# A change to a kernel

A Trainium2 kernel in Tile. Each change is traced through the code before it is run; then its result is given, and at the end why.

## The inputs

From the reference program:

~~~python
D_MODEL = 1024
BATCH = 1
SEQ = 1024
DEPTH = 1
DEC_BATCH = 1
DEC_SEQ = 64
PAST_LEN = 1024
CHUNK = 64
Q_BLOCK = 128
HEAD_DIM = 64
DIFF_HEADS = 4
SB_HEADS = 8
DIFF_WIDTH = DIFF_HEADS * 2 * HEAD_DIM
SB_WIDTH = SB_HEADS * HEAD_DIM
MIX_WIDTH = DIFF_WIDTH + SB_WIDTH
IN_WIDTH = 3 * MIX_WIDTH
D_FF = 4 * D_MODEL
EPS = 1e-6
NEG = -1e30
kernel_name = 'hymba_diff_stickbreaking_streaming_step'
_drawn_inputs = setup_inputs
def setup_inputs(seed: int = 0) -> dict:
    key = jax.random.key(seed)
    ks = jax.random.split(key, 24)
    f32 = jnp.float32
    nrm = lambda k, shape, s: jax.random.normal(k, shape, f32) * s
    gain = lambda k, shape: 1.0 + 0.1 * jax.random.normal(k, shape, f32)
    return {
        'x_prompt': nrm(ks[0], (BATCH, SEQ, D_MODEL), 1.0),
        'x_sample': nrm(ks[1], (DEC_BATCH, DEC_SEQ, D_MODEL), 1.0),
        'c_prompt': nrm(ks[2], (BATCH, D_MODEL), 1.0),
        'c_sample': nrm(ks[3], (DEC_BATCH, D_MODEL), 1.0),
        'cache_diff_k': nrm(ks[4], (DEPTH, DEC_BATCH, PAST_LEN, DIFF_HEADS, 2 * HEAD_DIM), 1.0),
        'cache_diff_v': nrm(ks[5], (DEPTH, DEC_BATCH, PAST_LEN, DIFF_HEADS, 2 * HEAD_DIM), 1.0),
        'cache_sb_k': nrm(ks[6], (DEPTH, DEC_BATCH, PAST_LEN, SB_HEADS, HEAD_DIM), 1.0),
        'cache_sb_v': nrm(ks[7], (DEPTH, DEC_BATCH, PAST_LEN, SB_HEADS, HEAD_DIM), 1.0),
        'w_ada': nrm(ks[8], (DEPTH, D_MODEL, 6 * D_MODEL), 0.2 * D_MODEL ** -0.5),
        'b_ada': nrm(ks[9], (DEPTH, 6 * D_MODEL), 0.02),
        'g_pre_mix': gain(ks[10], (DEPTH, D_MODEL)),
        'g_post_mix': gain(ks[11], (DEPTH, D_MODEL)),
        'w_in': nrm(ks[12], (DEPTH, D_MODEL, IN_WIDTH), D_MODEL ** -0.5),
        'lambda_q1': nrm(ks[13], (DEPTH, HEAD_DIM), 0.1),
        'lambda_k1': nrm(ks[14], (DEPTH, HEAD_DIM), 0.1),
        'lambda_q2': nrm(ks[15], (DEPTH, HEAD_DIM), 0.1),
        'lambda_k2': nrm(ks[16], (DEPTH, HEAD_DIM), 0.1),
        'diff_subln_g': gain(ks[17], (DEPTH, 2 * HEAD_DIM)),
        'w_out': nrm(ks[18], (DEPTH, MIX_WIDTH, D_MODEL), MIX_WIDTH ** -0.5),
        'g_pre_ffn': gain(ks[19], (DEPTH, D_MODEL)),
        'g_post_ffn': gain(ks[20], (DEPTH, D_MODEL)),
        'w_up': nrm(ks[21], (DEPTH, D_MODEL, D_FF), D_MODEL ** -0.5),
        'w_down': nrm(ks[22], (DEPTH, D_FF, D_MODEL), D_FF ** -0.5),
    }
def setup_inputs(seed=0):
    import zlib
    import numpy as np
    out = dict(_drawn_inputs(seed))
    spreads = {}
    factors = {'cache_sb_k': 8.0,
     'cache_sb_v': 5.734,
     'g_post_mix': 4.371,
     'lambda_q1': 8.0,
     'lambda_k1': 8.0,
     'lambda_q2': 8.0,
     'lambda_k2': 8.0,
     'diff_subln_g': 5.767,
     'g_pre_ffn': 3.845,
     'g_post_ffn': 4.733}
    for name, (base, spread) in spreads.items():
        noise = np.random.default_rng([zlib.crc32(name.encode()), seed]).standard_normal(out[name].shape)
        drawn = base * np.exp(spread * noise) if base else spread * noise
        out[name] = __import__('jax').numpy.asarray(drawn.astype(out[name].dtype))
    for name, factor in factors.items():
        out[name] = (out[name] * factor).astype(out[name].dtype)
    return out
~~~

## The kernel

This version passes the check below. Parts that the changes do not touch are left out, as marked.

~~~python
from contextlib import ExitStack
import numpy as np
import concourse.bass as bass
import concourse.tile as tile
from concourse import mybir
from concourse.masks import make_identity
F32 = mybir.dt.float32
F32R = mybir.dt.float32r
BF16 = mybir.dt.bfloat16
AF = mybir.ActivationFunctionType
ALU = mybir.AluOpType
P = 128
D = 1024
KT = D // P
TP = 1024
TS = 64
PAST = 1024
DFF = 4096
EPS = 1e-6
LAM_INIT = 0.2
BIG = 1e30
GRP = ((0, 384), (384, 384), (768, 320))
NTT = 9
def fr(ap):
    return ap.bitcast(F32)
def build(tc, I, O):
    nc = tc.nc
    ctx = ExitStack()
    sb = ctx.enter_context(tc.tile_pool(name="sb", bufs=1))
    pp = ctx.enter_context(tc.tile_pool(name="pp", bufs=2, space=bass.MemoryType.PSUM))
    dr = ctx.enter_context(tc.tile_pool(name="dr", bufs=1, space=bass.MemoryType.DRAM))
    at = tc.tile_pool(name="at", bufs=1)
    atp = at.__enter__()
    BUFS = dict(h=6, w=6, raw=3, qk=10, v=2, s=11)
    def big(name, tag, shape, dt=F32R):
        return sb.tile(shape, dt, tag=tag, name=name, bufs=BUFS[tag])
    def small(shape, name, tag, dt=F32, bufs=2):
        return sb.tile(shape, dt, tag=tag, name=name, bufs=bufs)
    def brief(shape, name, tag, dt=F32, bufs=2):
        return atp.tile(shape, dt, tag=tag, name=name, bufs=bufs)
    def bank(name, tag):
        return pp.tile([P, 512], F32, tag=tag, name=name)
    load = nc.sync.dma_start
    mm = nc.tensor.matmul
    def split(src, hi, lo, eh=None, el=None):
        (eh or nc.scalar.copy)(hi, src)
        (el or nc.vector).tensor_tensor(lo, src, fr(hi), ALU.subtract)
    def halves(name, n=2):
        return [big(f"{name}_{i}", "s", [P, 512], F32) for i in range(n)]
    ident = sb.tile([P, P], F32, name="ident")
    make_identity(nc, ident)
    mhalf = sb.tile([P, 1], F32, name="mhalf")
    nc.vector.memset(mhalf, -0.5)
    zero = brief([P, P], "zero", "od")
    nc.vector.memset(zero, 0.0)
    def rstd(ss, rows, name, add=EPS, inv=1.0 / D):
        r = small([P, 1], name, "rs", bufs=4)
        nc.gpsimd.tensor_scalar(r[:rows], ss, inv, add, ALU.mult, ALU.add)
        nc.gpsimd.tensor_tensor(r[:rows], r[:rows], mhalf[:rows], ALU.pow)
        return r
    def sumsq(srcs, rows, name, scratch):
        ss = small([P, 2], name, "ss", bufs=4)
        for i, (a, jk) in enumerate(zip(srcs, scratch)):
            nc.scalar.activation(jk[:rows, : a.shape[-1]], a, AF.Square, accum_out=ss[:rows, i : i + 1])
        if len(srcs) == 2:
            nc.gpsimd.tensor_tensor(ss[:rows, 0:1], ss[:rows, 0:1], ss[:rows, 1:2], ALU.add)
        return ss[:rows, 0:1]
    x_p = I["x_prompt"].rearrange("b t d -> (b t) d")
    x_s = I["x_sample"].rearrange("b t d -> (b t) d")
    def x_rows(m):
        return (x_p[m * P : (m + 1) * P, :], P) if m < 8 else (x_s, TS)
    def load_halves(tiles, src, rows):
        for i, t in enumerate(tiles):
            load(t[:rows], src[:, 512 * i : 512 * i + 512])
    def group_tiles(name):
        return [[big(f"{name}{c}{g}", "h", [P, KT, 384]) for c in "hl"] for g in range(3)]
    cs = brief([33, P], "cs", "mx", bufs=1)
    colT = sb.tile([P, 33], F32, name="colT")
    load(cs[0:8], I["g_pre_mix"].rearrange("o (k p) -> (o k) p", p=P))
# ... lines 80 to 83 left out
    sel = sb.tile([5, 2], F32, name="sel")
    load(sel, I["sel"])
    def norm_rows(xs, rows, name):
        xn = halves("xn" + name)
        r = rstd(sumsq([x[:rows] for x in xs], rows, "ss" + name, xn), rows, "rs" + name)
        for x, y in zip(xs, xn):
            nc.scalar.activation(y[:rows], x[:rows], AF.Copy, scale=r[:rows])
        return xn
    def rows_T(xn, rows, name, evac):
        for half in range(2):
            ps = bank(f"pt{name}{half}", "tr")
            for i in range(4):
                nc.tensor.transpose(ps[:, i * P : i * P + rows], xn[half][:rows, i * P : (i + 1) * P], ident[:rows, :rows])
            evac(half, ps.rearrange("p (k c) -> p k c", k=4)[:, :, :rows])
    def norm_inplace(m):
        src, rows = x_rows(m)
        if m < 3:
            xs = halves(f"x{m}")
            load_halves(xs, src, rows)
        else:
            x = big(f"x{m}", "qk" if m < 8 else "v", [P, 1024], F32)
            load(x[:rows], src)
            xs = [x[:, :512], x[:, 512:]]
        jk = [small([P, 512], f"jk{m}{i}", "ah") for i in range(2)]
        r = rstd(sumsq([x[:rows] for x in xs], rows, f"ssa{m}", jk), rows, f"rsa{m}")
        for x in xs:
            nc.gpsimd.tensor_scalar(x[:rows], x[:rows], r[:rows], None, ALU.mult)
        return xs
    xn = [norm_inplace(m) for m in range(3)]
    ps = bank("pcol", "pj")
    nc.tensor.transpose(ps[:, :33], cs, ident[:33, :33])
    nc.vector.tensor_copy(colT, ps[:, :33])
    gsub = sb.tile([P, 1], F32, name="gsub")
    nc.vector.tensor_scalar(gsub, colT[:, 16:17], 1.0 - LAM_INIT, None, ALU.mult)
    sc = sb.tile([P, KT, 2], F32, name="sc")
    cv = colT[:, 17:33].rearrange("p (j k) -> p k j", j=2)
    nc.scalar.activation(sc, cv, AF.Sigmoid)
    nc.vector.tensor_tensor(sc, sc, cv, ALU.mult)
    sc4 = sb.tile([P, KT, 4], F32R, name="sc4")
    nc.scalar.copy(sc4[:, :, 0:2], sc)
    nc.vector.tensor_tensor(sc4[:, :, 2:4], sc, fr(sc4[:, :, 0:2]), ALU.subtract)
    lam4 = small([P, 4, 64], "lam4", "ah")
    for i, n in enumerate(("lambda_q1", "lambda_k1", "lambda_q2", "lambda_k2")):
        load(lam4[:, i, :], I[n][0].partition_broadcast(P))
    nlam = sb.tile([P, 1], F32, name="nlam")
    lsum = sb.tile([P, 2], F32, name="lsum")
    for i in range(2):
        nc.vector.tensor_tensor(lam4[:, 2 * i, :], lam4[:, 2 * i, :], lam4[:, 2 * i + 1, :], ALU.mult)
        nc.scalar.activation(lam4[:, 2 * i + 1, :], lam4[:, 2 * i, :], AF.Copy, accum_out=lsum[:, i : i + 1])
    nc.scalar.activation(lsum, lsum, AF.Exp)
    nc.vector.tensor_tensor(nlam, lsum[:, 1:2], lsum[:, 0:1], ALU.subtract)
    nc.vector.tensor_scalar(nlam, nlam, -LAM_INIT, None, ALU.add)
    sgn = sb.tile([P, 1], F32, name="sgn")
    nc.vector.memset(sgn, 1.0)
    nc.vector.tensor_copy(sgn[64:128], nlam[64:128])
    gD = dr.tile([4, 5, 512], F32, name="gD")
    w_ada = I["w_ada"][0].rearrange("(k p) n -> p k n", p=P)
    def ada_rows(c0, exact, name):
        R = small([5, 512], "R" + name, "al")
        ps = bank("pa" + name, "pj")
        if exact:
            nc.vector.memset(R, 0.0)
        load(R[4:5, :], I["b_ada"][:, c0 : c0 + 512])
        for q in range(4):
            raw = big(f"ar{name}{q}", "qk" if exact else "raw", [P, 2, 512], F32)
            load(raw, w_ada[:, 2 * q : 2 * q + 2, c0 : c0 + 512])
            if exact:
                for i in range(2):
                    k = 2 * q + i
                    mm(ps[0:2, :], lhsT=sc[:, k, :], rhs=raw[:, i, :], start=(k == 0), stop=(k == 7))
            else:
                hi, lo = big(f"ah{name}{q}", "w", [P, 2, 512]), big(f"al{name}{q}", "w", [P, 2, 512])
                split(raw, hi, lo)
                for i in range(2):
                    k = 2 * q + i
                    mm(ps[0:4, :], lhsT=sc4[:, k, :], rhs=hi[:, i, :], start=(k == 0), stop=False)
                    mm(ps[0:4, :], lhsT=sc4[:, k, :], rhs=lo[:, i, :], start=False, stop=(k == 7))
                    yield 0.43
        nc.vector.tensor_copy(R[0 : 2 if exact else 4], ps[0 : 2 if exact else 4])
        return R
    def ada_cols(R, name):
        ps = bank("pc" + name, "pj")
        for i in range(4):
            mm(ps[:, 2 * i : 2 * i + 2], lhsT=R[:, i * P : (i + 1) * P], rhs=sel[:, 0:2], start=True, stop=True)
        return ps[:, 0:8].rearrange("p (k j) -> p k j", j=2)
    def modulation(first, exact, gcol, name):
        A = sb.tile([P, KT, 2], F32, name="A" + name)
        B = sb.tile([P, KT, 2], F32, name="B" + name)
        def gen():
            for half in range(2):
                ks = slice(4 * half, 4 * half + 4)
                R = yield from ada_rows(first + 512 * half, exact, f"{name}s{half}")
                nc.vector.tensor_copy(B[:, ks, :], ada_cols(R, f"{name}s{half}"))
                R = yield from ada_rows(first + D + 512 * half, exact, f"{name}g{half}")
                gb = colT[:, gcol + 4 * half : gcol + 4 * half + 4].unsqueeze(2).broadcast_to([P, 4, 2])
                nc.vector.scalar_tensor_tensor(A[:, ks, :], ada_cols(R, f"{name}g{half}"), 1.0, gb, ALU.add, ALU.mult)
        return A, B, gen()
    def gate_rows(first, name, slot):
        for half in range(2):
            R = yield from ada_rows(first + 512 * half, False, f"{name}{half}")
            load(gD[2 * slot + half], R)
    def gate(gpost, name, slot, tag):
        GG = big("G" + name, tag, [P, 2, 1024], F32)
        for j, rows in ((0, P), (1, TS)):
            load(GG[:rows, j], gpost[0].partition_broadcast(rows))
        for half in range(2):
            R = small([5, 512], f"RG{name}{half}", "al")
            load(R, gD[2 * slot + half])
            cols = slice(512 * half, 512 * half + 512)
            for j, rows in ((0, P), (1, TS)):
                ps = bank(f"pg{name}{half}{rows}", "pj")
                mm(ps[:rows, :], lhsT=sel[:, j : j + 1].broadcast_to([5, rows]), rhs=R, start=True, stop=True)
                nc.vector.tensor_tensor(GG[:rows, j, cols], ps[:rows, :], GG[:rows, j, cols], ALU.mult)
        return GG
    A1, B1, g_ = modulation(0, True, 0, "m1")
    for _ in g_:
        pass
    def split_T(xt, dst, m, rows):
        g, off = m // 3, (m % 3) * P
        for i, x in enumerate(xt):
            ks = slice(4 * i, 4 * i + 4)
            hi, lo = (a[:, ks, off : off + rows] for a in dst[g])
            split(x[:, :, :rows], hi, lo)
            if m == 8:
                nc.vector.tensor_tensor(dst[g][0][:, ks, 320:384], x[:, :, :rows], fr(hi), ALU.subtract)
    def modulated_T(xn, m, A, B, dst, name):
        rows, j = x_rows(m)[1], int(m == 8)
        xt = [a.rearrange("p (k c) -> p k c", k=4) for a in halves(f"xt{name}")]
        def evac(half, ps):
            for i in range(4):
                k = 4 * half + i
                o, a, b = xt[half][:, i, :rows], A[:, k, j : j + 1], B[:, k, j : j + 1]
                if half == 0:
                    nc.vector.tensor_scalar(o, ps[:, i], a, b, ALU.mult, ALU.add)
                else:
                    nc.scalar.activation(o, ps[:, i], AF.Identity, bias=b, scale=a)
        rows_T(xn, rows, name, evac)
        split_T(xt, dst, m, rows)
    hT = group_tiles("h1")
    for m in range(3):
        modulated_T(xn[m], m, A1, B1, hT, f"a{m}")
    w_in = I["w_in"][0].rearrange("(k p) n -> p k n", p=P)
    mixD = dr.tile([KT, P, TP + TS], F32, name="mixD")
    xD = dr.tile([NTT, P, D], F32, name="xD")
    smD = dr.tile([8, P, 2, TS], F32, name="smD")
    smV = dr.tile([8, TS, P], F32, name="smV")
    bd = atp.tile([P, 2, P], F32R, name="bd")
    for i in range(2):
        nc.scalar.copy(bd[:, i, :], zero)
    def weights(src, shape, name, tags=("w", "w"), el=None):
        raw = big(name + "r", "raw", shape, F32)
        hi, lo = big(name + "h", tags[0], shape), big(name + "l", tags[1], shape)
        load(raw, src)
        split(raw, hi, lo, el=el or nc.gpsimd)
        return hi, lo
    def dense_T(ps, w, act, g, per=1):
        n = GRP[g][1]
        (wh, wl), (hh, hl) = w, act[g]
        for k in range(KT):
            mm(ps[:, :n], lhsT=wh[:, k, :], rhs=hh[:, k, :n], start=(k == 0), stop=False)
            mm(ps[:, :n], lhsT=wh[:, k, :], rhs=hl[:, k, :n], start=False, stop=False)
            mm(ps[:, :n], lhsT=wl[:, k, :], rhs=hh[:, k, :n], start=False, stop=(k == 7))
            yield 3 * n / 2400
    def unit_cols(u):
        return (u * P, 512 + u * P, 1024 + u * P) if u < 4 else tuple(1536 + 512 * i + (u - 4) * P for i in range(3))
    def family(u):
        return (0, u * P) if u < 4 else (1, (u - 4) * P)
# ... lines 251 to 256 left out
        c0, n = GRP[g]
# ... lines 258 to 271 left out
    U = [dict() for _ in range(8)]
    def proj_weights(u, i):
        c = unit_cols(u)[i]
        return weights(w_in[:, :, c : c + P], [P, KT, P], f"w{'qkv'[i]}{u}")
    def proj_q(u, g, wq):
        c0, n = GRP[g]
        qs = -0.125 if u < 4 else 0.125
        if g == 0:
            U[u]["Q"] = [big(f"Q{u}{m}", "qk", [P, TP]) for m in range(2)]
        Q = U[u]["Q"]
        ps = bank(f"pq{u}{g}", "pj")
        yield from dense_T(ps, wq, hT, g)
        w = min(n, TP - c0)
        for m in range(2):
            r, o = slice(64 * m, 64 * m + 64), slice(64 - 64 * m, 128 - 64 * m)
            nc.scalar.mul(Q[m][r, c0 : c0 + w], ps[r, :w], qs)
            nc.vector.scalar_tensor_tensor(Q[m][o, c0 : c0 + w], ps[r, :w], qs, fr(Q[m][r, c0 : c0 + w]), ALU.mult, ALU.subtract)
        if g == 2:
            qsm = brief([P, TS], f"qsm{u}", "ms", bufs=1)
            nc.scalar.mul(qsm, ps[:, 256:320], qs)
            load(smD[u, :, 0, :], qsm)
    def proj_k(u, g, wk):
        c0, n = GRP[g]
        if g == 0:
            U[u]["Kd"] = [big(f"K{u}{m}", "qk", [P, TP]) for m in range(2)]
            U[u]["Kl"] = big(f"Kl{u}", "qk", [P, TP])
        Kd, Kl = U[u]["Kd"], U[u]["Kl"]
        ps = bank(f"pk{u}{g}", "pj")
        yield from dense_T(ps, wk, hT, g)
        w = min(n, TP - c0)
        cols = slice(c0, c0 + w)
        kf = small([P, 384], f"kf{u}{g}", "kf", bufs=2)
        nc.scalar.copy(kf[:, :n], ps[:, :n])
        for m in range(2):
            r, o = slice(64 * m, 64 * m + 64), slice(64 - 64 * m, 128 - 64 * m)
            nc.scalar.copy(Kd[m][r, cols], ps[r, :w])
            nc.scalar.copy(Kd[m][o, cols], ps[r, :w])
            nc.vector.tensor_tensor(Kl[r, cols], ps[r, :w], fr(Kd[m][r, cols]), ALU.subtract)
        if g == 2:
            load(smD[u, :, 1, :], kf[:, 256:320])
        natural(kf, u, g, kout, f"k{u}{g}")
        yield 0.33
    def proj_v(u, g, wv):
        c0, n = GRP[g]
        if g == 0:
            U[u]["V"] = big(f"V{u}", "v", [P, 8, 2, P])
        V = U[u]["V"]
        ps = bank(f"pv{u}{g}", "pj")
        yield from dense_T(ps, wv, hT, g)
        vf = small([P, 384], f"vf{u}{g}", "kf", bufs=2)
        nc.scalar.copy(vf[:, :n], ps[:, :n])
        ptv, o = natural(vf, u, g, vout, f"v{u}{g}")
        if g == 2:
            load(smV[u], o[:TS, 2])
        ms = slice(3 * g, min(3 * g + 3, 8))
        src = ptv[:, : ms.stop - ms.start]
        if u < 4:
            h_, l_ = V[:, ms, 0, :], V[:, ms, 1, :]
        else:
            q4 = V.rearrange("p m a (b d) -> p m (a b) d", b=2)
            h_, l_ = q4[:, ms, 0::3, :], q4[:, ms, 1:3, :]
            src = src.rearrange("p t (a d) -> p t a d", a=2)
        split(src, h_, l_)
        yield 0.33
    def proj(u):
        wq, wk = proj_weights(u, 0), proj_weights(u, 1)
        for g in range(3):
            yield from proj_q(u, g, wq)
        wv = proj_weights(u, 2)
        for g in range(3):
            yield from proj_k(u, g, wk)
        for g in range(3):
            yield from proj_v(u, g, wv)
    def qk(u, m, t, c0, w, name):
        S = U[u]
        ps = bank(name, "qk")
        r, qt = slice(64 * m, 64 * m + 64), slice(P * t, P * t + P)
        mm(ps[:, :w], lhsT=S["Q"][m][:, qt], rhs=S["Kd"][m][:, c0 : c0 + w], start=True, stop=False)
        mm(ps[:, :w], lhsT=S["Q"][m][r, qt], rhs=S["Kl"][r, c0 : c0 + w], start=False, stop=True)
        return ps[:, :w]
    def chunks(W):
        return [(c, min(512, W - c)) for c in range(0, W, 512)]
    def transposed(srcs, name, kr=P):
        pt = bank("pt" + name, "tr")
        for i, a in enumerate(srcs):
            nc.tensor.transpose(pt[:kr, i * P : (i + 1) * P], a, ident)
        n = len(srcs) * P
        ah, al = (small([P, 512], f"{x}{name}", x, F32R, bufs=2) for x in ("ah", "al"))
        split(pt[:kr, :n], ah[:kr, :n], al[:kr, :n])
        return ah, al
    def apply_rows(po, parts, values):
        n = sum(len(p[0]) for p in parts)
        done = 0
        pend = []
        def times(ah, al, blocks, kr):
            nonlocal done
            for i in range(len(blocks)):
                v = values(done)
                mm(po[:, 0:256], lhsT=ah[:kr, i * P : (i + 1) * P], rhs=v.rearrange("p a d -> p (a d)"), start=(done == 0), stop=False, skip_group_check=True)
                mm(po[:, 0:P], lhsT=al[:kr, i * P : (i + 1) * P], rhs=v[:, 0, :], start=False, stop=(done == n - 1), skip_group_check=True)
                done += 1
        for blocks, kr, name, pre in parts:
            if pre:
                pre()
            pend.append((*transposed(blocks, name, kr), blocks, kr))
            yield 0.11 * len(blocks)
            if len(pend) == 2:
                times(*pend.pop(0))
                yield 0.8
        yield 0.1
        while pend:
            times(*pend.pop(0))
            yield 0.8
    tables = {}
    def exp_rows(e, mn, l, name):
        for i, a in enumerate(e):
            nc.scalar.activation(a, a, AF.Exp, bias=mn, scale=-1.0, accum_out=l[:, i : i + 1])
        for i in range(1, len(e)):
            nc.vector.tensor_tensor(l[:, 0:1], l[:, 0:1], l[:, i : i + 1], ALU.add)
    def to_mix(u, od, rows, c0, mx, dst, name):
        pt = bank(f"pm{name}", "tr")
        nc.tensor.transpose(pt[:, :rows], od[:rows], ident[:rows, :rows])
        nc.scalar.activation(mx, pt[:, :rows], AF.Copy, scale=gsub)
    mixes = {}
    class Diff:
        def __init__(self, u, t):
            self.u, self.t, self.name = u, t, f"{u}_{t}"
            self.cost = 0.33 * (t + 1) + 0.8 * (1 + t // 4) + 0.1
        def score(self):
            u, t = self.u, self.t
            if t == 0:
                tables[u] = big(f"T{u}", "raw", [P, 1024], F32)
                load(tables[u], I["dist"][u])
            T = tables[u]
            ch = chunks(P * (t + 1))
            self.e, self.l = [], []
            for m in range(2):
                s = halves(f"s{self.name}{m}", len(ch))
                e = [a[:, :w] for a, (_, w) in zip(s, ch)]
                mn = brief([P, 2], f"mn{self.name}{m}", "mn", bufs=4)
                for c, (c0, w) in enumerate(ch):
                    ps = qk(u, m, t, c0, w, f"pz{self.name}{m}{c}")
                    o = 896 - P * t + c0
                    nc.vector.tensor_tensor_reduce(
                        e[c], ps, T[:, o : o + w], op0=ALU.add, op1=ALU.min,
                        scale=1.0, scalar=(3e38 if c == 0 else mn[:, c - 1 : c]), accum_out=mn[:, c : c + 1])
                    yield 0.43 * w / 512
                l = brief([P, 2], f"l{self.name}{m}", "l", bufs=6)
                exp_rows(e, mn[:, len(ch) - 1 : len(ch)], l, self.name)
                self.e.append(e)
                self.l.append(l[:, 0:1])
            cf = brief([P, 1], f"cf{self.name}", "cf", bufs=3)
            nc.vector.reciprocal(cf, self.l[1])
            nc.vector.scalar_tensor_tensor(cf, self.l[0], nlam, cf, ALU.mult, ALU.mult)
            self.cf = cf
        def apply(self):
            u, t = self.u, self.t
            V = U[u]["V"]
            self.po = po = bank(f"po{self.name}", "pv")
            parts = []
            for c, (c0, w) in enumerate(chunks(P * (t + 1))):
                e0, e1 = self.e[0][c], self.e[1][c]
                def pre(e0=e0, e1=e1):
                    nc.vector.scalar_tensor_tensor(e0, e1, self.cf, e0, ALU.mult, ALU.add)
                parts.append(([e0[:, i : i + P] for i in range(0, w, P)], P, f"{self.name}{c}", pre))
            yield from apply_rows(po, parts, lambda j: V[:, j])
            le = brief([P, 1], f"le{self.name}", "le")
            nc.gpsimd.tensor_scalar(le, self.l[0], self.l[0], EPS, ALU.mult, ALU.mult)
            od = brief([P, P], f"od{self.name}", "od")
            o1 = brief([P, P], f"o1{self.name}", "o1", bufs=1)
            nc.scalar.copy(o1, po[:, P:256])
            nc.vector.tensor_tensor(od, po[:, 0:P], o1, ALU.add)
            r = rstd(sumsq([od], P, f"ssd{self.name}", [o1]), P, f"rsd{self.name}", add=le, inv=1.0 / P)
            nc.gpsimd.tensor_scalar(od, od, r, None, ALU.mult)
            self.od = od
        def finish(self):
            u, t = self.u, self.t
            if t % 2 == 0:
                mixes[u] = brief([P, 256], f"mx{self.name}", "mx", bufs=1)
            mx = mixes[u]
            to_mix(u, self.od, P, t * P, mx[:, (t % 2) * P : (t % 2 + 1) * P], None, self.name)
            if t % 2 == 1:
                load(mixD[u, :, (t - 1) * P : (t + 1) * P], mx)
    def stick(s, kp):
        n = len(s)
        for c in reversed(range(n)):
            w = s[c].shape[-1]
            k = kp[c][:, (1 if c == 0 else 0) : w][:, ::-1]
            nc.vector.tensor_tensor_scan(k, k, k, 1.0 if c == n - 1 else kp[c + 1][:, 0:1], ALU.mult, ALU.bypass)
            nc.vector.tensor_tensor(s[c][:, : w - 1], s[c][:, : w - 1], kp[c][:, 1:w], ALU.mult)
            if c < n - 1:
                nc.gpsimd.tensor_tensor(s[c][:, w - 1 : w], s[c][:, w - 1 : w], kp[c + 1][:, 0:1], ALU.mult)
    def earlier(s, kp, n):
        for a, f in ((s, 0.0), (kp, 1.0)):
            nc.gpsimd.affine_select(a, a, pattern=[[-1, n]], compare_op=ALU.is_gt, fill=f, base=0, channel_multiplier=1)
    class Stick:
        def __init__(self, u, q, hd):
            self.u, self.q, self.hd, self.name = u, q, hd, f"{u}_{q}{hd}"
            self.cost = 0.22 * (4 * q + 3) + 0.43 * (q + 1) + 0.1
        def score(self):
            u, q, hd = self.u, self.q, self.hd
            self.w = []
            for t in (2 * q, 2 * q + 1):
                ch = chunks(P * (t + 1))
                s, kp = ([a[:, :w] for a, (_, w) in zip(halves(f"{x}{self.name}{t}", len(ch)), ch)] for x in "sk")
                for c, (c0, w) in enumerate(ch):
                    ps = qk(u, hd, t, c0, w, f"pz{self.name}{t}{c}")
                    nc.scalar.activation(s[c], ps, AF.Sigmoid)
                    nc.scalar.activation(kp[c], ps, AF.Sigmoid, scale=-1.0)
                    yield 0.43 * w / 512
                earlier(s[-1][:, -P:], kp[-1][:, -P:], P)
                stick(s, kp)
                self.w.append(s)
        def apply(self):
            u, q, hd = self.u, self.q, self.hd
            r, o = slice(64 * hd, 64 * hd + 64), slice(64 - 64 * hd, 128 - 64 * hd)
            V = U[u]["V"]
            po = bank(f"po{self.name}", "pv")
            pend = []
            def times(jp, ah, al):
                for i in range(2):
                    j = 2 * jp + i
                    v = V[:, j, hd, :]
                    lone = j == 2 * q + 1
                    out = po[:, P:256] if lone else po[:, 0:256]
                    cc = slice(256, 384) if lone else slice(256 * i, 256 * i + 256)
                    mm(out, lhsT=v, rhs=ah[:, cc], start=(j == 0), stop=False, skip_group_check=True)
                    mm(out, lhsT=v, rhs=al[:, cc], start=False, stop=lone, skip_group_check=True)
            for jp in range(q + 1):
                blocks = [(j, t) for j in (2 * jp, 2 * jp + 1) for t in range(2) if not (j == 2 * q + 1 and t == 0)]
                src = [self.w[t][j // 4][:, (j % 4) * P : (j % 4 + 1) * P] for j, t in blocks]
                pend.append((jp, *transposed(src, f"{self.name}{jp}")))
                yield 0.11 * len(src)
                if len(pend) == 2:
                    times(*pend.pop(0))
                    yield 0.43
            yield 0.1
            while pend:
                times(*pend.pop(0))
                yield 0.43
            if hd == 0:
                mixes[u] = brief([P, 256], f"mx{self.name}", "mx", bufs=1)
            mx = mixes[u]
            ot = brief([P, 256], f"ot{self.name}", "so2", bufs=1)
            nc.scalar.copy(ot[r], po[o, 0:256])
            nc.vector.tensor_tensor(mx[r], po[r, 0:256], ot[r], ALU.add)
            if hd == 1:
                load(mixD[u, :, 256 * q : 256 * q + 256], mx)
        def finish(self):
            pass
    ck = [I[n].rearrange("l b (t p) h d -> p (l b t) (h d)", p=P) for n in ("cache_diff_k", "cache_sb_k")]
    cvv = [I[n].rearrange("l b (t p) h d -> p (l b t) (h d)", p=P) for n in ("cache_diff_v", "cache_sb_v")]
    SCH = ((0, 512), (512, 512), (1024, 64))
    class Sample:
        def __init__(self, u):
            self.u, self.name, self.cost = u, f"S{u}", 6.3
        def cache(self):
# ... lines 529 to 554 left out
            V = []
# ... lines 556 to 560 left out
        def products(self, c):
            w = SCH[c][1]
            ps = bank(f"pz{self.name}{c}", "qk")
            h_, l_ = self.keys[c]
            mm(ps[:, :w], lhsT=bd[:, 0, :], rhs=h_, start=True, stop=False)
            mm(ps[:, :w], lhsT=bd[:, 0, :], rhs=l_, start=False, stop=False)
            mm(ps[:, :w], lhsT=bd[:, 1, :], rhs=h_, start=False, stop=True)
            return ps[:, :w]
        def row(self, n):
            return halves(f"{n}{self.u}") + [brief([P, TS], f"{n}t{self.u}", "stl", bufs=2)]
        def score(self):
            u = self.u
            yield from self.cache()
            if u < 4:
                T = self.row("Ts")
                for a, (c0, w) in zip(T, SCH):
                    load(a, I["dist_s"][u, :, c0 : c0 + w])
                s = self.row("ss")
                mn = brief([P, 3], f"smn{u}", "smn")
                for c in range(3):
                    nc.vector.tensor_tensor_reduce(
                        s[c], self.products(c), T[c], op0=ALU.add, op1=ALU.min,
                        scale=1.0, scalar=(3e38 if c == 0 else mn[:, c - 1 : c]), accum_out=mn[:, c : c + 1])
                    yield 0.65
                l = brief([P, 3], f"sl{u}", "sl", bufs=2)
                exp_rows(s, mn[:, 2:3], l, f"s{u}")
                nc.vector.reciprocal(l[:, 0:1], l[:, 0:1])
                nc.vector.tensor_tensor(l[:, 0:1], l[:, 0:1], sgn, ALU.mult)
                self.l = l[:, 0:1]
            else:
                s, kp = self.row("ss"), self.row("sk")
                for c in range(3):
                    ps = self.products(c)
                    nc.scalar.activation(s[c], ps, AF.Sigmoid)
                    nc.scalar.activation(kp[c], ps, AF.Sigmoid, scale=-1.0)
                    yield 0.65
                for hd in range(2):
                    r = slice(64 * hd, 64 * hd + 64)
                    earlier(s[2][r], kp[2][r], TS)
                stick(s, kp)
            self.s = s
        def apply(self):
            u, s = self.u, self.s
            po = bank(f"po{self.name}", "pv")
            parts = [([s[c][:, i * P : (i + 1) * P] for i in range(4)], P, f"{self.name}{c}", None) for c in range(2)]
            yield from apply_rows(po, parts + [([s[2]], TS, f"{self.name}2", None)], self.V)
            o2 = brief([P, 256], f"so2{u}", "so2", bufs=1)
            od = brief([P, P], f"sod{u}", "od")
            if u < 4:
                nc.vector.tensor_scalar(o2, po[:, 0:256], self.l, None, ALU.mult)
                o3 = brief([P, P], f"so3{u}", "o1", bufs=1)
                nc.vector.tensor_tensor(o3, o2[:, 0:P], o2[:, P:256], ALU.add)
                nc.scalar.copy(od[:TS], o3[64:128])
                nc.vector.tensor_tensor(od[:TS], od[:TS], o3[:TS], ALU.add)
                r = rstd(sumsq([od[:TS]], TS, f"sss{u}", [o3]), TS, f"srs{u}", inv=1.0 / P)
                nc.gpsimd.tensor_scalar(od[:TS], od[:TS], r[:TS], None, ALU.mult)
            else:
                nc.scalar.copy(o2, po[:, 0:256])
                for hd in range(2):
                    r = slice(64 * hd, 64 * hd + 64)
                    nc.vector.tensor_tensor(od[r, 0:64], o2[r, 64 * hd : 64 * hd + 64], o2[r, 128 + 64 * hd : 192 + 64 * hd], ALU.add)
            self.od = od
        def finish(self):
            u = self.u
            ms = brief([P, TS], f"ms{u}", "ms", bufs=1)
            if u < 4:
                to_mix(u, self.od, TS, TP, ms, None, self.name)
            else:
                pt = bank(f"pm{self.name}", "tr")
                nc.tensor.transpose(pt[:64, :P], self.od[:, 0:64], ident)
                nc.scalar.copy(ms[0:64], pt[0:64, 0:64])
                nc.scalar.copy(ms[64:128], pt[0:64, 64:128])
            load(mixD[u, :, TP:], ms)
    def drain(gen):
        for _ in gen:
            pass
    class Filler:
        def __init__(self):
            self.todo, self.debt = [], 0.0
        def add(self, gen, cost, name=None):
            self.todo.append([gen, cost, name])
        def left(self):
            return sum(x[1] for x in self.todo)
        def spend(self, c):
            self.debt += c
            while self.debt > 0 and self.todo:
                x = next(self.todo[0][0], None)
                if x is None:
                    self.todo.pop(0)
                else:
                    self.todo[0][1] -= x
                    self.debt -= x
            if not self.todo:
                self.debt = 0.0
        def until(self, name):
            while any(x[2] == name for x in self.todo):
                drain(self.todo.pop(0)[0])
                self.debt = 0.0
    def merge(a, b):
        a, b = iter(a), iter(b)
        while True:
            x, y = next(a, None), next(b, None)
            if x is None and y is None:
                return
            yield (x or 0.0) + (y or 0.0)
    A2, B2, mod2 = modulation(3 * D, False, 8, "m2")
    w0 = [proj_weights(0, i) for i in range(3)]
    xn += [norm_inplace(m) for m in range(3, NTT)]
    def proj0(g):
        if g:
            for m in range(3 * g, 3 * g + 3):
                modulated_T(xn[m], m, A1, B1, hT, f"a{m}")
                yield 0.9
        for f, w in zip((proj_q, proj_k, proj_v), w0):
            yield from f(0, g, w)
    fill = Filler()
    sections = []
    for u in range(4):
        sections.append([Diff(u, t) for t in range(8)])
    for u in range(4, 8):
        sections.append([Stick(u, q, hd) for q in range(4) for hd in range(2)])
    for u in range(7):
        if u != 3:
            sections[u + 1].insert(1, Sample(u))
    sections[3].append(Sample(3))
    sections[7].append(Sample(7))
    steps = [st for sec in sections for st in sec]
    need = {}
    for u in range(1, 8):
        need[sections[u][0]] = f"p{u}"
    need[sections[0][3]], need[sections[0][6]] = "p0g1", "p0g2"
    drain(proj0(0))
    fill.add(proj0(1), 14, "p0g1")
    fill.add(proj0(2), 14, "p0g2")
    drain(steps[0].score())
    prev = None
    for u, sec in enumerate(sections):
        if u < 7:
            fill.add(proj(u + 1), 36, f"p{u + 1}")
        for gen in {4: [gate_rows(2 * D, "r1", 0)], 5: [mod2], 6: [gate_rows(5 * D, "r2", 1)]}.get(u, ()):
            fill.add(gen, 8 if u != 5 else 15)
        for i, st in enumerate(sec):
            j = steps.index(st)
            nxt = steps[j + 1] if j + 1 < len(steps) else None
            if nxt in need:
                fill.until(need[nxt])
            main = sum(x.cost for x in sec[i:]) - (sec[-1].cost if u < 7 else 0)
            ratio = fill.left() / max(main, 1.0)
            for c in merge(st.apply(), nxt.score() if nxt is not None else ()):
                fill.spend(c * ratio)
                if prev is not None:
                    prev.finish()
                    prev = None
            if prev is not None:
                prev.finish()
            prev = st
    for x in fill.todo:
        drain(x[0])
    prev.finish()
    wo = []
    w_out = I["w_out"][0].rearrange("(k p) n -> p k n", p=P)
    for k in range(KT):
        wo.append(weights(w_out[:, k, :], [P, 1024], f"wo{k}", ("w", "w") if k < 3 else ("qk", "qk")))
    mT = group_tiles("m")
    for g, (c0, n) in enumerate(GRP):
        hi, lo = mT[g]
        for k in range(KT):
            st = big(f"mst{g}{k}", "s", [P, 512], F32)
            load(st[:, :n], mixD[k, :, c0 : c0 + n])
            split(st[:, :n], hi[:, k, :n], lo[:, k, :n])
            if g == 2:
                nc.vector.tensor_tensor(hi[:, k, 320:384], st[:, 256:320], fr(hi[:, k, 256:320]), ALU.subtract)
    GG1 = gate(I["g_post_mix"], "g1", 0, "v")
    def post(name, src2, rows, G, res, out):
        jk = [small([P, 512], f"jk{i}{name}", "ah") for i in range(2)]
        r = rstd(sumsq(src2, rows, "ss" + name, jk), rows, "rs" + name)
        for i in range(2):
            cols = slice(512 * i, 512 * i + 512)
            nc.vector.scalar_tensor_tensor(out[i][:rows], src2[i], r[:rows], G[:rows, cols], ALU.mult, ALU.mult)
            nc.vector.tensor_tensor(out[i][:rows], out[i][:rows], res[i][:rows], ALU.add)
    h2 = [None] * 3
    pend = []
    def tail_T(m, xn):
        g = m // 3
        if h2[g] is None:
            h2[g] = [big(f"h2{c}{g}", "h", [P, KT, 384]) for c in "hl"]
        modulated_T(xn, m, A2, B2, h2, f"b{m}")
    for m in range(NTT):
        g, off = m // 3, (m % 3) * P
        hi, lo = mT[g]
        src, rows = x_rows(m)
# ... lines 752 to 780 left out
    ffp = ctx.enter_context(tc.tile_pool(name="ff", bufs=1))
    acc = [big(f"acc{m}", "qk", [P, 1024], F32) for m in range(NTT)]
    NB = DFF // 256
# ... lines 784 to 797 left out
    def split_weights(src, shape, name, pool, tag, bufs, el):
        raw = big(name + "r", "raw", shape, F32)
        hi, lo = (pool.tile(shape, F32R, tag=tag, name=name + x, bufs=bufs) for x in "hl")
        load(raw, src)
        split(raw, hi, lo, el=el)
        return hi, lo
    def up_weights(b, i):
        pool, tag, bufs = (sb, "w", BUFS["w"]) if i else (ffp, "w2", 2)
        return split_weights(w_up[:, :, (2 * b + i) * P : (2 * b + i + 1) * P], [P, KT, P], f"wu{b}{i}", pool, tag, bufs, nc.vector)
    def down_weights(b, i, spare=False):
        pool, tag, bufs = (ffp, "w2", 2) if spare else (sb, "w", BUFS["w"])
        return split_weights(w_dn[:, 2 * b + i, :], [P, 1024], f"wd{b}{i}", pool, tag, bufs, nc.vector if i else nc.gpsimd)
    def up(b, i, g, wu, hid):
        n = GRP[g][1]
        rh, rl = hid[g]
        ps = bank(f"pu{b}{g}{i}", "pj")
        drain(dense_T(ps, wu, h2, g))
        sq = small([P, 384], f"sq{b}{g}{i}", "kf")
        nc.scalar.activation(sq[:, :n], ps[:, :n], AF.Relu)
        nc.vector.tensor_tensor(sq[:, :n], sq[:, :n], sq[:, :n], ALU.mult)
        split(sq[:, :n], rh[i][:, :n], rl[i][:, :n])
        if g == 2:
            nc.vector.tensor_tensor(rh[i][:, 320:384], sq[:, 256:320], fr(rh[i][:, 256:320]), ALU.subtract)
# ... lines 821 to 837 left out
    y_s = O["y_sample"].rearrange("b t d -> (b t) d")
    def finish(m, G):
        rows = P if m < 8 else TS
        a = [acc[m][:, :512], acc[m][:, 512:]]
        if m == 8:
            a2 = halves("ya")
            for i in range(2):
                nc.scalar.copy(a2[i][:TS], a[i][64:128])
                nc.vector.tensor_tensor(a[i][:TS], a[i][:TS], a2[i][:TS], ALU.add)
        x = halves(f"xf{m}")
        load_halves(x, xD[m, :rows, :], rows)
        post(f"f{m}", [h[:rows] for h in a], rows, G, x, a)
        load(y_p[m * P : (m + 1) * P, :] if m < 8 else y_s, acc[m][:rows])
# ... lines 851 to 876 left out
_INS = [
# ... lines 878 to 881 left out
_OUTS = [
# ... lines 883 to 897 left out
    sel = np.zeros((5, 2), np.float32)
    sel[[0, 2, 4], 0] = 1
    sel[[1, 3, 4], 1] = 1
    return {"dist": dist.astype(np.float32), "dist_s": dist_s.astype(np.float32), "sel": sel}
def kernel(**inputs):
# ... lines 903 to 905 left out
    arrays, I, O = {}, {}, {}
    given = {n: np.ascontiguousarray(inputs[n]) for n in _INS}
    given.update(constants())
    for name, a in given.items():
        arrays[f"in_{name}"] = a
        I[name] = nc.dram_tensor(f"in_{name}", a.shape, mybir.dt.from_np(a.dtype), kind="ExternalInput").ap()
    for name, shape in _OUTS:
        O[name] = nc.dram_tensor(f"out_{name}", shape, F32, kind="ExternalOutput").ap()
# ... lines 914 to 918 left out
~~~

## The check

Each version is built for the chip and then run in the instruction-level simulator with its race detector on. The run must end, and the outputs must be finite and agree with the reference within bounds. A version can fail by a data race, a semaphore race, a deadlock, NaN or inf, wrong values, a read of memory that it has not written, or a refusal by the build. The simulator fills memory that was never written with NaN and refuses most reads of bytes that still belong to an earlier tile. Tile gives a tile its slot at its first write; tiles of one tag take their slots in the order in which the code first writes them, while other ready work may be reordered; a deadlock over slots is found when the kernel is built. The race detector takes semaphore waits and drains, with what follows from them, as order. Queue order serves between TensorE's matmuls and transposes, except in the row-tile case below; on another engine it does not order a compute instruction's write after an earlier compute instruction's read, whatever the distance. It also counts as data races, when nothing orders them, two engines on one PSUM bank and 32-partition quadrant, reads included; two matmuls from different row tiles of one tiling mode into one bank and quadrant; and two Pool instructions in which different Q7 cores both read or both write the same 16 partitions, the cores being counted from each operand's start partition. A wait on an engine's compute instruction covers its earlier compute instructions. Most reads of SBUF or PSUM bytes last written under another tensor's name are refused, padding included.

## Change 1, to the kernel above

~~~diff
--- before.py
+++ after.py
@@ -333,15 +333,16 @@
             src = src.rearrange("p t (a d) -> p t a d", a=2)
         split(src, h_, l_)
         yield 0.33
-    def proj(u):
-        wq, wk = proj_weights(u, 0), proj_weights(u, 1)
-        for g in range(3):
-            yield from proj_q(u, g, wq)
-        wv = proj_weights(u, 2)
-        for g in range(3):
-            yield from proj_k(u, g, wk)
-        for g in range(3):
-            yield from proj_v(u, g, wv)
+    PW = {}
+    def proj(u, g):
+        if u == 0 and g:
+            for m in range(3 * g, 3 * g + 3):
+                modulated_T(xn[m], m, A1, B1, hT, f"a{m}")
+                yield 0.9
+        for i, f in enumerate((proj_q, proj_k, proj_v)):
+            if g == 0 and (u, i) not in PW:
+                PW[u, i] = proj_weights(u, i)
+            yield from f(u, g, PW[u, i])
     def qk(u, m, t, c0, w, name):
         S = U[u]
         ps = bank(name, "qk")
@@ -652,6 +653,13 @@
                     self.debt -= x
             if not self.todo:
                 self.debt = 0.0
+        def cost_to(self, name):
+            c = 0.0
+            for x in self.todo:
+                c += x[1]
+                if x[2] == name:
+                    return c
+            return 0.0
         def until(self, name):
             while any(x[2] == name for x in self.todo):
                 drain(self.todo.pop(0)[0])
@@ -664,15 +672,9 @@
                 return
             yield (x or 0.0) + (y or 0.0)
     A2, B2, mod2 = modulation(3 * D, False, 8, "m2")
-    w0 = [proj_weights(0, i) for i in range(3)]
+    for i in range(3):
+        PW[0, i] = proj_weights(0, i)
     xn += [norm_inplace(m) for m in range(3, NTT)]
-    def proj0(g):
-        if g:
-            for m in range(3 * g, 3 * g + 3):
-                modulated_T(xn[m], m, A1, B1, hT, f"a{m}")
-                yield 0.9
-        for f, w in zip((proj_q, proj_k, proj_v), w0):
-            yield from f(0, g, w)
     fill = Filler()
     sections = []
     for u in range(4):
@@ -685,35 +687,37 @@
     sections[3].append(Sample(3))
     sections[7].append(Sample(7))
     steps = [st for sec in sections for st in sec]
-    need = {}
-    for u in range(1, 8):
-        need[sections[u][0]] = f"p{u}"
-    need[sections[0][3]], need[sections[0][6]] = "p0g1", "p0g2"
-    drain(proj0(0))
-    fill.add(proj0(1), 14, "p0g1")
-    fill.add(proj0(2), 14, "p0g2")
+    need = []
+    for u in range(8):
+        sec = [st for st in sections[u] if not isinstance(st, Sample)]
+        for st, g in zip((sec[0], sec[3], sec[6]) if u < 4 else (sec[0], sec[2], sec[6]), range(3)):
+            need.append((steps.index(st), (u, g)))
+    cost = [st.cost for st in steps]
+    drain(proj(0, 0))
+    others = {4: [(gate_rows(2 * D, "r1", 0), 8)], 5: [(mod2, 15)], 6: [(gate_rows(5 * D, "r2", 1), 8)]}
+    for u in range(8):
+        for g in range(3):
+            if u + g:
+                fill.add(proj(u, g), 12, (u, g))
+            if g == 0:
+                for gen, c in others.get(u - 1, ()):
+                    fill.add(gen, c)
     drain(steps[0].score())
     prev = None
-    for u, sec in enumerate(sections):
-        if u < 7:
-            fill.add(proj(u + 1), 36, f"p{u + 1}")
-        for gen in {4: [gate_rows(2 * D, "r1", 0)], 5: [mod2], 6: [gate_rows(5 * D, "r2", 1)]}.get(u, ()):
-            fill.add(gen, 8 if u != 5 else 15)
-        for i, st in enumerate(sec):
-            j = steps.index(st)
-            nxt = steps[j + 1] if j + 1 < len(steps) else None
-            if nxt in need:
-                fill.until(need[nxt])
-            main = sum(x.cost for x in sec[i:]) - (sec[-1].cost if u < 7 else 0)
-            ratio = fill.left() / max(main, 1.0)
-            for c in merge(st.apply(), nxt.score() if nxt is not None else ()):
-                fill.spend(c * ratio)
-                if prev is not None:
-                    prev.finish()
-                    prev = None
+    for j, st in enumerate(steps):
+        nxt = steps[j + 1] if j + 1 < len(steps) else None
+        for i, mark in need:
+            if i == j + 1:
+                fill.until(mark)
+        ratio = max([fill.cost_to(mark) / sum(cost[j : i - 1]) for i, mark in need if i > j + 1 and sum(cost[j : i - 1]) > 0] + [0.0])
+        for c in merge(st.apply(), nxt.score() if nxt is not None else ()):
+            fill.spend(c * ratio)
             if prev is not None:
                 prev.finish()
-            prev = st
+                prev = None
+        if prev is not None:
+            prev.finish()
+        prev = st
     for x in fill.todo:
         drain(x[0])
     prev.finish()
~~~

### Trace

1. The diff, hunk by hunk.
 - `proj(u)` becomes `proj(u, g)`. Weight triples sit in a dict `PW`, are made when `g == 0`, and are read for g = 0, 1, 2. Tags: "w" (6 slots), "raw" (3), "pj" banks (2), "qk", "v".
 - `cost_to` in `Filler` is host arithmetic only.
 - `w0` becomes `PW[0, i]`; `proj0` is folded into `proj`.
 - `need` becomes a list of (step index, (u, g)). All fill work is queued up front, and the three extra generators (`gate_rows` r1, `mod2`, `gate_rows` r2) are queued after (5,0), (6,0), (7,0).
 - The main loop runs over `steps`, with the ratio taken from `cost_to` and `cost`.

2. Names and Python control flow. `PW` is filled for u = 0 before `drain(proj(0, 0))`. `xn`, `A1`, `B1` and `hT` exist by then. `cost[j : i - 1]` is guarded by its sum being above 0, and `+ [0.0]` keeps `max` non-empty. Nothing fails on the host.

3. Are the deadlines early enough for the reads? For Diff the steps t = 0, 3, 6 carry groups 0, 1, 2. t = 2 reads columns up to 383, inside group 0; t = 3 reads 384 to 511, group 1; t = 6 starts at 768, group 2. For Stick, `sec[2]` is q = 1, hd = 0, whose t = 3 reaches column 511, group 1; q = 2 reaches 767; `sec[6]` is q = 3, which needs group 2. `if i == j + 1: fill.until(mark)` runs before `nxt.score()`. The V blocks split the same way: group 0 gives m = 0 to 2, and the apply of t = 2 reads block 2 at most. Those reads are covered.

4. Does Sample still find its row data? `smD[u]` and `smV[u]` are written by (u, 2), which is forced before step 6 of section u. Sample(u) stands in section u+1 or at the end of section 3 or 7. Its cache lines are partly left out, but the order in which the scratch is written precedes it. No suspicion remains here.

5. "qk" slots. A unit takes Q twice, Kd twice and Kl once, so 5 of 10. At the start x3 to x7 hold 5, and unit 0 takes the other 5. Unit 1 comes after (0,1) and (0,2) in the queue, and those are the last readers of x3 to x7. The queue is strictly in order: `spend` takes `todo[0]`, `until` pops index 0. As far as the printed lines show, for a later unit u+2 the slots come from unit u, whose readers are in section u. Its deadline is the start of section u+2, and the paced rate spreads the work between. Whether rounding could ever start it before section u ends depends on the exact costs; nothing definite is seen.

6. "w" slots inside an ordinary unit. `weights` makes hi and lo, both tag "w", so one triple is 3 x 2 = 6 tiles: the whole of `w=6`. In (1,0): wq1 hi/lo want the slots of wq0, whose last reader is `proj_q` of (0,2), earlier in code. Next wk1 wants wk0's, read last in (0,2), and wv1 likewise. All earlier, so unit to unit the rotation moves. After (u,0) all six slots hold unit u's triple, and they stay held until (u,2) has read them, because `yield from f(u, g, PW[u, i])` reads the same tiles at g = 1 and g = 2.

7. What stands between (u,0) and (u,2)? The queue loop reads:
 `if u + g: fill.add(proj(u, g), 12, (u, g))` then `if g == 0: for gen, c in others.get(u - 1, ())`.
 For u = 1 to 4, `others.get(0..3)` is empty, so (u,0), (u,1), (u,2) follow each other. For u = 5, g = 0: `others.get(4)` is `gate_rows(2 * D, "r1", 0)`. The queue order is thus (5,0), r1, (5,1), (5,2). In the old code `proj(5)` was queued whole and r1 came after all of it; there the old triple had no later readers.

8. Does r1 need "w"? `gate_rows` calls `ada_rows(..., False, ...)`. In the non-exact branch:
 `hi, lo = big(f"ah{name}{q}", "w", ...), big(f"al{name}{q}", "w", ...)`.
 So its first trip, half = 0, q = 0, needs two "w" slots. The holders at that point are wq5h, wq5l, wk5h, wk5l, wv5h, wv5l: six of six. Each has readers still to come in (5,1) and (5,2). The slot for `ahr100` can be given only after one of these tiles is released, the earliest being wq5 after `proj_q(5, 2)`.

9. Can the scheduler save this by running (5,1) and (5,2) first? The weights wq5 are there and `hT` is complete, so the operands of `proj_q(5, 1)` are ready. Its output bank is `bank(f"pq{u}{g}", "pj")`, tag "pj", 2 slots. r1's bank is `bank("pa" + name, "pj")`, coming before pq51 in code. Tiles of one tag are first written in code order. The first write of `par10` is
 `mm(ps[0:4, :], lhsT=sc4[:, k, :], rhs=hi[:, i, :], start=(k == 0), ...)`,
 which reads `hi`, that is, `ahr100`. That tile has no slot. So `par10` cannot be first written, so pq51 cannot be first written, so `proj_q(5, 1)` and `proj_q(5, 2)` do not run, so wq5 is not released. wk5 and wv5 wait on pk51, pv51 and later ones, also "pj" and also behind `par10`.

10. Is there another way out of the ring? `BUFS` gives w=6, and no earlier tile leaves a slot over, since wv5's first writes took the last ones in `proj_v(5, 0)`. Could wv5 be written after `ahr100`? Code order within the tag says wv5 first, and (5,0) ends before r1 is popped from `todo`. Could r1 be traced elsewhere through `until`? `until((5, 1))` drains `todo[0]` up to the mark, so r1 is still traced before (5,1). The ring is independent of the pacing.

11. The remaining spots. `mod2` after (6,0) and r2 after (7,0) repeat the pattern with the same six slots, later. `ada_rows` also takes R from tag "al", shared with `transposed`'s lo tile, 2 slots; R stays held while the ring stands, only adding to the blockage. For u = 0 the new code gives the same order as `proj0`, with the six w tiles made before `norm_inplace`, and nothing of tag "w" stands between (0,0) and (0,2).

12. Data hazards: the hunks add no manual wait, and Tile derives the order of all new reads and writes. No new operand form appears. No bank is shared beyond the existing "pj", "qk", "tr", "pv" tags, and SBUF sizes are unchanged.

13. Weighing. The order of PSUM and SBUF accesses, the deadlines and the unit-to-unit slots close. The one fault found is certain on every schedule: with r1 queued between (5,0) and (5,1), `ahr100` waits for wq5's slot, wq5 waits for `proj_q(5, 1)` and `proj_q(5, 2)`, and those wait behind `par10` in tag "pj", which waits for `ahr100`. The cycle over slots should be found while the kernel is built, before any value is computed. The forecast is a deadlock.

Verdict before the run: it deadlocks (chance of passing: 4 in 100).

### Result

The version deadlocked.

~~~text
DeadlockException: Deadlock detected!
Tile ahr100_5370 (needed by I-5372, InstTensorCopy from kernel.py::46) is waiting for a slot of tag 'w' of pool 'sb' (bufs=6); all of that tag's slots are held by wk5h_5126, wk5l_5127, wq5h_4997, wq5l_4998, wv5h_5246, wv5l_5247.
Tile arr103_5446 (needed by I-5447, InstDMACopy from kernel.py::149) is waiting for a slot of tag 'raw' of pool 'sb' (bufs=3); all of that tag's slots are held by arr100_5368, arr101_5400, arr102_5423.
Tile pt4_212_5564 (needed by I-5565, InstMatmult from kernel.py::358) is waiting for a slot of tag 'tr' of pool 'pp' (bufs=2); all of that tag's slots are held by pt4_210_5478, pt4_211_5506.
Tile al4_210_5484 (needed by I-5486, InstTensorTensor from kernel.py::47) is waiting for a slot of tag 'al' of pool 'sb' (bufs=2); all of that tag's slots are held by Rr10_5365, Rr11_5462.
Tile pz5_0010_5815 (needed by I-5816, InstMatmult from kernel.py::350) is waiting for a slot of tag 'qk' of pool 'pp' (bufs=2); all of that tag's slots are held by pz4_3171_5706, pz5_0000_5790.
Tile k4_317_1_5682 (needed by I-5710, InstActivation from kernel.py::481) is waiting for a slot of tag 's' of pool 'sb' (bufs=11); all of that tag's slots are held by k4_317_0_5681, s4_214_1_5326, s4_215_1_5390, s4_306_0_5487, s4_306_1_5488, s4_307_0_5545, s4_307_1_5546, s4_316_0_5626, s4_316_1_5627, s4_317_0_5679, s4_317_1_5680.
If the tiles on a line above must be live at the same time, raise bufs= for their tag or give some of them another tag.
  line 918, in kernel: with tile.TileContext(nc) as tc:
~~~

## Trying a fix

Steps 8 and 9 found it: `ahr100_5370` asks for tag 'w' (bufs=6), held by `wq5h` to `wv5l`, whose readers in (5,1) and (5,2) stand behind r1 in tag "pj". The extras must precede (u,0), when the old triple has no later reader; this mends `mod2` and r2 too.

~~~diff
--- before.py
+++ after.py
@@ -698,9 +698,9 @@
     for u in range(8):
         for g in range(3):
-            if u + g:
-                fill.add(proj(u, g), 12, (u, g))
             if g == 0:
                 for gen, c in others.get(u - 1, ()):
                     fill.add(gen, c)
+            if u + g:
+                fill.add(proj(u, g), 12, (u, g))
     drain(steps[0].score())
     prev = None
~~~

The queue becomes (4,2), r1, (5,0), (5,1), (5,2), and likewise for `mod2` and r2. Each extra finds "w" tiles whose readers all come earlier in code, and nothing in the queue asks for "w" inside a unit's three groups. `BUFS` is unchanged. The pacing shifts, since `cost_to((5, 0))` now counts r1's 8. The main risk is a second slot ring in sections 5 to 7, likely only if the left-out Sample cache lines take "w" or "raw". Chance of passing: 80 in 100.

The patched version passed the check.

The run confirms that the version now builds and that its outputs agree with the reference within bounds in the simulator; the patched version was not run on a chip. The patch cures the fault for the check, at `mod2` and r2 as well, and keeps the groups, the marks and the rule for the pacing, though the ratios shift as the forecast says. It gives up only the place of the three extras between (u,0) and (u,1). The extras need not precede (u,0), as the forecast has it: after (u,2) the triple has no later reader either, and the version before the change queued r1 there. Also, (u,0) itself asks for "w" for its own triple; what holds is that no other entry of the queue does so between a unit's first and last group. The forecast's risk in the left-out Sample lines was a guess, and no fault showed there.

## Why change 1 failed

The rule that decides it is given with the check: tiles of one tag are first written in the order in which the code writes them. It holds the later "pj" banks of (5,1) and (5,2) behind r1's bank. The message lists no PSUM tile of tag "pj", so this closing edge rests on the code and that rule.

Before the change, `proj(u + 1)` was queued whole ahead of r1, so no reader of its triple was left behind r1.

On a chip. The build stops while the instructions are being ordered, so no program exists and nothing reaches a chip.

The trace in hindsight. Steps 7 to 9 decided it, and they hold. Step 10 slips on one detail: wv5's first writes come from `proj_weights`, called in `proj(5, 0)` just before `proj_v(5, 0)`, not from `proj_v` itself; its conclusion stands. Step 11's remark that R stays held is borne out by Rr10 and Rr11, which hold both "al" slots.

The second and third places in step 11 are gone from the patched version, which queues `mod2` after (5,2) and r2 after (6,2). Step 5's doubt about the "qk" tiles of pool sb is not in the message, and the patched version built with the new pacing. Step 4 rests partly on left-out cache lines.

To carry over. When a generator is split into pieces that share tiles across the pieces, list what is queued between the first and last piece, and check whether it needs a slot of a tag the held tiles fill, while its own tiles come first in another tag that the later pieces need.
